# A change to a kernel

A Trainium2 kernel in Tile for eight cores. Each change is traced through the code before it is run; then its result is given, and at the end why.

## The inputs

From the reference program:

~~~python
D_MODEL = 1024
BATCH = 1
SEQ = 512
DEPTH = 1
GRID_W = 64
HEAD_DIM = 64
N_Q_HEADS = 8
N_KV_HEADS = 2
Q_PER_KV = N_Q_HEADS // N_KV_HEADS
ATTN_WIDTH = N_Q_HEADS * HEAD_DIM
KV_WIDTH = N_KV_HEADS * HEAD_DIM
Q_BLOCK = 128
ROPE_THETA = 10000.0
AXIAL_DIM = HEAD_DIM // 2
SSD_D_INNER = D_MODEL
SSD_HEADDIM = 64
SSD_HEADS = SSD_D_INNER // SSD_HEADDIM
SSD_GROUPS = 2
SSD_HEADS_PER_GROUP = SSD_HEADS // SSD_GROUPS
SSD_STATE = 128
CONV_K = 5
CHUNK = 128
CONV_CH = SSD_D_INNER + 2 * SSD_GROUPS * SSD_STATE
N_BRANCH = 2
D_FF = ((8 * D_MODEL // 3 + 255) // 256) * 256
EPS = 1e-6
IN_SPLITS = (ATTN_WIDTH, KV_WIDTH, KV_WIDTH, SSD_D_INNER, CONV_CH, 2 * SSD_HEADS, N_BRANCH * D_MODEL)
D_IN_PROJ = sum(IN_SPLITS)
kernel_name = "hybrid_gqa_ssd_gated_sandwich_block"
_drawn_inputs = setup_float32
def setup_float32(seed: int = 0) -> dict:
    key = jax.random.key(0)
    ks = jax.random.split(key, 24)
    L = DEPTH
    nrm = lambda k, shape, fan_in: jax.random.normal(k, shape, jnp.float32) * fan_in ** -0.5
    gain = lambda k, shape: 1.0 + 0.05 * jax.random.normal(k, shape, jnp.float32)
    dt0 = jnp.exp(jax.random.uniform(ks[6], (2, L, SSD_HEADS), jnp.float32, math.log(1e-3), math.log(1e-1)))
    dt_bias = dt0 + jnp.log(-jnp.expm1(-dt0))
    a_log = jnp.log(jax.random.uniform(ks[7], (2, L, SSD_HEADS), jnp.float32, 1.0, 16.0))
    return {
        "x": jax.random.normal(ks[0], (BATCH, SEQ, D_MODEL), jnp.float32),
        "w_in": nrm(ks[1], (L, D_MODEL, D_IN_PROJ), D_MODEL),
        "q_norm": gain(ks[2], (L, HEAD_DIM)),
        "k_norm": gain(ks[3], (L, HEAD_DIM)),
        "conv_w": nrm(ks[4], (L, CONV_K, CONV_CH), CONV_K),
        "conv_b": 0.02 * jax.random.normal(ks[5], (L, CONV_CH), jnp.float32),
        "dt_bias_f": dt_bias[0],
        "dt_bias_b": dt_bias[1],
        "a_log_f": a_log[0],
        "a_log_b": a_log[1],
        "d_skip": 1.0 + 0.1 * jax.random.normal(ks[8], (L, SSD_HEADS), jnp.float32),
        "ssd_norm": gain(ks[9], (L, SSD_D_INNER)),
        "w_attn_proj": nrm(ks[10], (L, ATTN_WIDTH, D_MODEL), ATTN_WIDTH),
        "w_ssd_proj": nrm(ks[11], (L, SSD_D_INNER, D_MODEL), SSD_D_INNER),
        "w_out": nrm(ks[12], (L, D_MODEL, D_MODEL), D_MODEL),
        "norm1_pre": gain(ks[13], (L, D_MODEL)),
        "norm1_post": gain(ks[14], (L, D_MODEL)),
        "norm2_pre": gain(ks[15], (L, D_MODEL)),
        "norm2_post": gain(ks[16], (L, D_MODEL)),
        "w_gate_up": nrm(ks[17], (L, D_MODEL, 2 * D_FF), D_MODEL),
        "w_down": nrm(ks[18], (L, D_FF, D_MODEL), D_FF),
    }
def setup_float32(seed=0):
    import zlib
    import numpy as np
    out = dict(_drawn_inputs(seed))
    spreads = {}
    factors = {'q_norm': 8.0, 'k_norm': 8.0, 'conv_b': 2.845}
    for name, (base, spread) in spreads.items():
        noise = np.random.default_rng([zlib.crc32(name.encode()), seed]).standard_normal(out[name].shape)
        drawn = base * np.exp(spread * noise) if base else spread * noise
        out[name] = __import__('jax').numpy.asarray(drawn.astype(out[name].dtype))
    for name, factor in factors.items():
        out[name] = (out[name] * factor).astype(out[name].dtype)
    return out
def setup_inputs():
    return {k: jnp.asarray(v).astype(jnp.bfloat16) for k, v in setup_float32(0).items()}
~~~

## The kernel

This version passes the check below.

~~~python
from contextlib import ExitStack
import numpy as np
import ml_dtypes
import concourse.bass as bass
from concourse import mybir
F32 = mybir.dt.float32
BF = mybir.dt.bfloat16
ALU = mybir.AluOpType
ACT = mybir.ActivationFunctionType
AX = mybir.AxisListType
GROUPS = [list(range(8))]
EPS = 1e-6
def input_shard_spec():
    return {}
def _consts():
    p = np.arange(128)
    mf = (p[:, None] <= p[None, :]).astype(float)
    mb = (p[:, None] >= p[None, :]).astype(float)
    sel = np.zeros((128, 4, 128))
    for h in range(4):
        sel[h * 3:h * 3 + 3, h, :] = 1.0
    inv = 10000.0 ** (-np.arange(0, 32, 2, dtype=np.float32) / 32)
    ang = np.zeros((128, 4, 2, 16), np.float32)
    for b in range(4):
        t = b * 128 + p
        ang[:, b, 0] = (t // 64).astype(np.float32)[:, None] * inv
        ang[:, b, 1] = (t % 64).astype(np.float32)[:, None] * inv
    cb = np.concatenate([np.eye(128), np.ones((128, 128)), mf, mb, 1e30 * (1 - mf), 1e30 * (1 - mb),
                         sel.reshape(128, 512)], axis=1)
    cf = np.concatenate([np.cos(ang).reshape(128, 128), np.sin(ang).reshape(128, 128)], axis=1).astype(np.float32)
    return cb.astype(ml_dtypes.bfloat16), cf
def kernel(tc, ins, outs):
    nc = tc.nc
    pe, dve, act, pool, sp = nc.tensor, nc.vector, nc.scalar, nc.gpsimd, nc.sync
    cb_np, cf_np = _consts()
    cb_d = nc.inline_tensor(cb_np, name="const_bf")
    cf_d = nc.inline_tensor(cf_np, name="const_f32")
    pid = nc.partition_id()
    grp = pid // 4
    x = ins["x"][0]
    w_in = ins["w_in"][0]
    out = outs[0][0]
    with (ExitStack() as stack, tc.sbuf_pool(name="sb", bufs=1) as sb, tc.psum_pool(name="ps", bufs=8) as ps,
          tc.manual_schedule(engines={mybir.EngineType.Activation, mybir.EngineType.PE,
                                      mybir.EngineType.DVE, mybir.EngineType.Pool,
                                      mybir.EngineType.SP})):
        def T(shape, dt, name, tag=None):
            return sb.tile(shape, dt, name=name, tag=tag or name)
        def P(shape=(128, 512), dt=F32, tag="bank"):
            return ps.tile(list(shape), dt, name=tag, tag=tag, bufs=6 if tag == "bank" else 2)
        def A():
            return P(tag="acc")
        rga = T([128, 8, 64], BF, "rga")
        rgs = T([128, 8, 64], BF, "rgs")
        ry = T([128, 8, 64], BF, "ry")
        ra = T([128, 8, 64], BF, "ra")
        hall = [T([128, 8, 2, 64], BF, f"hall{j}") for j in range(4)]
        rpart = [T([128, 8, 2 if j < 3 else 1, 64], BF, f"rpart{j}") for j in range(5)]
        rbc = [T([128, 8, 64], BF, f"rbc{j}") for j in range(2)]
        rout = [T([128, 8, 256], BF, f"rout{j}") for j in range(2)]
        shared = [rga, rgs, ry, ra] + hall + rpart + rout + rbc
        def tmp(name):
            return sb.tile([128, 512], F32, name=name, tag="tmp", bufs=4)
        zero = T([128, 512], BF, "zero")
        dve.memset(zero[:], 0.0)
        def warm(n):
            b = P()
            for _ in range(n):
                pe.matmul(b[:], lhsT=zero[:, 0:128], rhs=zero[:], start=True, stop=True)
        pr = T([64, 128], BF, "pr")
        prn = T([32, 128], BF, "prn")
        dve.memset(pr[32:64, :], 0.0)
        xs = [T([128, 1024], BF, f"x{t}", f"big{t}") for t in range(4)]
        for t in range(4):
            sp.dma_start(out=xs[t][:], in_=x[t * 128:(t + 1) * 128, :])
            if t == 0:
                sp.dma_start(out=pr[0:8, :], in_=ins["norm1_pre"][0].rearrange("(a b) -> a b", b=128))
        cb = T([128, 1280], BF, "cb")
        cf = T([128, 256], F32, "cf")
        pool.dma_start(out=cb[:, 0:256], in_=cb_d[:, 0:256])
        gqk = T([128, 2, 64], BF, "gqk")
        pool.dma_start(out=gqk[:, 0, :], in_=ins["q_norm"][0].partition_broadcast(128))
        pool.dma_start(out=gqk[:, 1, :], in_=ins["k_norm"][0].partition_broadcast(128))
        pool.dma_start(out=cf[:], in_=cf_d[:, :])
        p4 = T([128, 2, 4], BF, "p4")
        for j, nm in ((1, "a_log"), (0, "dt_bias")):
            for k, d in enumerate(["f", "b"]):
                pool.dma_start(out=p4[:, j, 2 * k:2 * k + 2],
                               in_=ins[f"{nm}_{d}"][0, bass.ds(pid * 2, 2)].partition_broadcast(128))
        cw, cbias = ins["conv_w"][0], ins["conv_b"]
        act.preload_act_table_set("natural_log_exp_and_others")
        act.dma_start(out=pr[38:58, :], in_=cw[:, 1024:1536].rearrange("t (c p) -> t c p", p=128))
        act.dma_start(out=pr[58:62, :], in_=cbias[0, 1024:1536].rearrange("(c p) -> c p", p=128))
        dsk = T([128, 1], BF, "dsk")
        for h in range(2):
            pool.dma_start(out=dsk[h * 64:(h + 1) * 64, :],
                           in_=ins["d_skip"][0, bass.ds(pid * 2 + h, 1)].partition_broadcast(64))
        def wcols(tile, dst, off, n, eng=sp):
            eng.dma_start(out=tile[:, :, dst:dst + n],
                          in_=w_in[:, bass.ds(off, n)].rearrange("(k p) c -> p k c", p=128))
        wt = T([128, 8, 196], BF, "wt")
        wx = T([128, 8, 128], BF, "wx")
        wBC = T([128, 8, 512], BF, "wBC")
        wz = T([128, 8, 128], BF, "wz")
        wga = T([128, 8, 128], BF, "wga")
        wgs = T([128, 8, 128], BF, "wgs")
        sp.dma_start(out=pr[32:37, :], in_=cw[:, bass.ds(pid * 128, 128)])
        sp.dma_start(out=pr[37:38, :], in_=cbias[:, bass.ds(pid * 128, 128)])
        wcols(wt, 0, pid * 64, 64)
        wcols(wt, 64, 512 + grp * 64, 64)
        wcols(wt, 128, 640 + grp * 64, 64)
        wcols(wt, 192, 3328 + pid * 2, 2)
        wcols(wt, 194, 3344 + pid * 2, 2)
        wcols(wBC, 0, 2816, 512)
        wcols(wx, 0, 1792 + pid * 128, 128)
        sp.dma_start(out=cb[:, 256:1280], in_=cb_d[:, 256:1280])
        for j, nm in enumerate(["norm1_post", "norm2_pre", "norm2_post", "ssd_norm"]):
            sp.dma_start(out=prn[8 * j:8 * j + 8, :], in_=ins[nm][0].rearrange("(a b) -> a b", b=128))
        wcols(wz, 0, 768 + pid * 128, 128)
        wcols(wga, 0, 3360 + pid * 128, 128)
        wcols(wgs, 0, 4384 + pid * 128, 128)
        wap = T([128, 8, 512], BF, "wap")
        wsp = T([128, 8, 1024], BF, "wsp")
        wo = T([128, 8, 1024], BF, "wo")
        wg = T([128, 8, 352], BF, "wg")
        wu = T([128, 8, 352], BF, "wu")
        wd = T([128, 3, 1024], BF, "wd")
        xo = T([64, 1024], BF, "xo")
        hold = T([1, 4], BF, "hold")
        def load_proj(after):
            sp.dma_start(out=hold[:, 0:2], in_=after)
            for j in range(2):
                sp.dma_start(out=wap[64 * j:64 * j + 64], in_=ins["w_attn_proj"][0][:, 512 * j:512 * j + 512]
                              .rearrange("(k p) c -> p k c", p=64))
            sp.dma_start(out=xo[:], in_=x[bass.ds(pid * 64, 64), :])
            sp.dma_start(out=wsp[:], in_=ins["w_ssd_proj"][0].rearrange("(k p) c -> p k c", p=128))
            sp.dma_start(out=wo[:], in_=ins["w_out"][0].rearrange("(k p) c -> p k c", p=128))
        def load_ffn(after):
            sp.dma_start(out=hold[:, 2:4], in_=after)
            wgu = ins["w_gate_up"][0]
            sp.dma_start(out=wg[:], in_=wgu[:, bass.ds(pid * 352, 352)].rearrange("(k p) c -> p k c", p=128))
            sp.dma_start(out=wu[:], in_=wgu[:, bass.ds(2816 + pid * 352, 352)].rearrange("(k p) c -> p k c", p=128))
            wdn = ins["w_down"][0]
            sp.dma_start(out=wd[:, 0:2, :],
                          in_=wdn[bass.ds(pid * 352, 256), :].rearrange("(k p) c -> p k c", p=128))
            sp.dma_start(out=wd[0:96, 2, :], in_=wdn[bass.ds(pid * 352 + 256, 96), :])
            for h in range(2):
                sp.dma_start(out=gpost[64 * h:64 * h + 64, :],
                              in_=ins["norm2_post"][0][512 * h:512 * h + 512].partition_broadcast(64))
        gpost = T([128, 512], BF, "gpost")
        ident, ones, triF, triB, bigF, bigB = (cb[:, i * 128:(i + 1) * 128] for i in range(6))
        sel = cb[0:12, 768:1280].rearrange("p (h m) -> p h m", h=4)
        cosv, sinv = (cf[:, 128 * i:128 + 128 * i].rearrange("p (b a i) -> p b a i", b=4, a=2)
                      for i in range(2))
        mhalf = T([128, 4], F32, "mhalf")
        dve.memset(mhalf[:], -0.5)
        epst = T([128, 1], F32, "epst")
        dve.memset(epst[:], EPS)
        LNEXP, SILU, EXP = "natural_log_exp_and_others", "silu_and_others", "exp_and_others"
        def rsqrt(dst, src, scale, n):
            v = sb.tile([128, 64], F32, name="rsq", tag="rsq", bufs=4)
            act.activation(v[:, 0:n], src, ACT.Ln, scale=scale, bias=epst[:])
            act.activation(dst, v[:, 0:n], ACT.Exp, scale=-0.5)
        gq = T([128, 2, 64], F32, "gq")
        pool.tensor_copy(gq[:, 0, :], gqk[:, 0, :])
        pool.tensor_scalar(gq[:, 1, :], gqk[:, 1, :], 8.0, None, ALU.mult)
        cosg = T([128, 4, 2, 64], F32, "cosg")
        sing = T([128, 4, 2, 64], F32, "sing")
        for j in range(2):
            cv, sv = (t[:, :, j, :].rearrange("p b (a h i) -> p b a h i", a=2, h=2) for t in (cosg, sing))
            gv = gq[:, j, :].rearrange("p (a h i) -> p a h i", a=2, h=2)
            for h in range(2):
                gb = [gv[:, :, q, :].unsqueeze(1).broadcast_to([128, 4, 2, 16]) for q in range(2)]
                pool.tensor_tensor(cv[:, :, :, h, :], cosv, gb[h], ALU.mult)
                pool.tensor_tensor(sv[:, :, :, h, :], sinv, gb[1 - h], ALU.mult)
        ea = T([128, 4], F32, "ea")
        ssq = T([128, 4, 2], F32, "ssq")
        sst = T([128, 4], F32, "sst")
        rst = T([128, 4], F32, "rst")
        drs = T([128, 4, 128], BF, "drs")
        warm(10)
        def squares(t):
            scr = tmp("scr")[:].bitcast(BF)
            act.activation(scr[:, 0:512], xs[t][:, 0:512], ACT.Square, accum_out=ssq[:, t, 0:1])
            dve.scalar_tensor_tensor(scr[:, 512:1024], xs[t][:, 512:1024], 1.0, xs[t][:, 512:1024],
                                     ALU.mult, ALU.mult, accum_out=ssq[:, t, 1:2])
        def scales(p):
            q = slice(2 * p, 2 * p + 2)
            dve.tensor_tensor(sst[:, q], ssq[:, q, 0], ssq[:, q, 1], ALU.add)
            rsqrt(rst[:, q], sst[:, q], 1.0 / 1024, 2)
        def diags(p):
            for t in (2 * p, 2 * p + 1):
                dve.tensor_scalar(drs[:, t, :], ident, rst[:, t:t + 1], None, ALU.mult)
        squares(0)
        squares(1)
        scales(0)
        squares(2)
        diags(0)
        g1 = T([128, 8], F32, "g1")
        tp2 = P((128, 40), BF)
        pe.transpose(tp2[:, 0:8], pr[0:8, :], ident[0:8, 0:8])
        dve.tensor_copy(g1[:], tp2[:, 0:8])
        xT = T([128, 8, 516], BF, "xT")
        dve.memset(xT[:, :, 0:2], 0.0)
        dve.memset(xT[:, :, 514:516], 0.0)
        xb = [P() for _ in range(4)] + [P(), P(), A(), A()]
        def xbank(p, k):
            return xb[4 * p + k // 2][:, (k % 2) * 256:(k % 2) * 256 + 256]
        def flip_x(p):
            for k in range(8):
                for t in range(2):
                    pe.matmul(xbank(p, k)[:, t * 128:(t + 1) * 128], lhsT=xs[2 * p + t][:, k * 128:(k + 1) * 128],
                              rhs=drs[:, 2 * p + t, :], start=True, stop=True)
        def evac_x(p, ks):
            n = slice(256 * p + 2, 256 * p + 258)
            for k in ks:
                if k % 4 < 2:
                    dve.tensor_scalar(xT[:, k, n], xbank(p, k), g1[:, k:k + 1], None, ALU.mult)
                else:
                    act.activation(xT[:, k, n], xbank(p, k), ACT.Copy, scale=g1[:, k:k + 1])
        flip_x(0)
        for _ in range(4):
            pe.matmul(xb[4][:], lhsT=zero[:, 0:128], rhs=zero[:], start=True, stop=True)
        squares(3)
        scales(1)
        evac_x(0, range(4))
        diags(1)
        evac_x(0, range(4, 8))
        flip_x(1)
        prT = T([128, 32], F32, "prT")
        tpp = tp2[:, 8:40]
        pe.transpose(tpp, pr[32:64, :], ident[32:64, 32:64])
        dve.tensor_scalar(prT[:], tpp, 0.5, None, ALU.mult)
        diagbc = T([128, 20, 128], BF, "diagbc")
        for t in range(3):
            pool.tensor_tensor(diagbc[:, 4 * t:4 * t + 4, :], ident.unsqueeze(1).broadcast_to([128, 4, 128]),
                               prT[:, 6 + 4 * t:10 + 4 * t].unsqueeze(2).broadcast_to([128, 4, 128]), ALU.mult)
        def act_diags(a, b):
            for i in range(a, b):
                act.activation(diagbc[:, i, :], ident, ACT.Copy, scale=prT[:, 6 + i:7 + i])
        evac_x(1, range(8))
        xh = T([128, 8, 68], BF, "xh")
        dve.tensor_copy(xh[:], xT[:, :, bass.ds(pid * 64, 68)])
        act.activation(ea[:], p4[:, 1, :], ACT.Exp)
        act_diags(12, 15)
        dskf = T([128, 1], F32, "dskf")
        v1 = T([128, 4, 64], BF, "v1")
        dtr = T([128, 4, 4], F32, "dtr")
        stk = T([128, 4, 384], BF, "stk")
        qb = []
        for hb in range(2):
            bk = P()
            v = bk[:, 0:392].rearrange("p (b c) -> p b c", b=2)
            for b in range(2):
                n = (2 * hb + b) * 128 + 2
                for k in range(8):
                    pe.matmul(v[:, b, :], lhsT=xT[:, k, n:n + 128], rhs=wt[:, k, :], start=(k == 0), stop=(k == 7))
            qb.append(v)
        cc = stack.enter_context(tc.collective(replica_groups=GROUPS, shared_outs=[t[:] for t in shared], sems=16))
        A2A = "R P S F -> S P R F"
        H, R_ = [], []
        def rstd(hb):
            rs = T([128, 2, 2], F32, f"rs{hb}")
            v = T([128, 2, 2], F32, f"rv{hb}")
            pool.tensor_scalar(v[:], H[hb][1][:], 64 * EPS, None, ALU.add)
            pool.tensor_tensor(rs[:], v[:], mhalf[:].rearrange("p (b j) -> p b j", b=2), ALU.pow)
            return rs
        def sumsq(hb):
            dve.tensor_reduce(H[hb][1][:], H[hb][5][:], AX.X, ALU.add)
        for hb in range(2):
            v = qb[hb]
            bs = slice(2 * hb, 2 * hb + 2)
            sq = T([128, 2, 2, 64], F32, f"sq{hb}")
            qkv = v[:, :, 0:128].rearrange("p b (j d) -> p b j d", j=2)
            act.activation(sq[:], qkv, ACT.Square)
            if hb == 0:
                act_diags(15, 20)
            t1 = T([128, 2, 2, 64], F32, f"qc{hb}")
            t2 = T([128, 2, 128], F32, f"qs{hb}")
            dve.tensor_tensor(dtr[:, bs, :], v[:, :, 192:196], p4[:, 0:1, :].broadcast_to([128, 2, 4]), ALU.add)
            dve.tensor_tensor(t1[:], qkv, cosg[:, bs], ALU.mult)
            rv, ov, gv = (t.rearrange("p b (a h i) -> p b a h i", a=4, h=2)
                          for t in (v[:, :, 0:128], t2[:], sing[:, bs].rearrange("p b j d -> p b (j d)")))
            H.append((bs, T([128, 2, 2], F32, f"ss{hb}"), t1, t2, ov, sq))
            if hb == 1:
                sumsq(1)
                R_.append(rstd(1))
            for h in range(2):
                dve.tensor_tensor(ov[:, :, :, h, :], rv[:, :, :, 1 - h, :], gv[:, :, :, h, :], ALU.mult)
            if hb == 0:
                sumsq(0)
                R_.append(rstd(0))
                diag = T([128, 5, 128], BF, "diag")
                for j in range(5):
                    dve.tensor_scalar(diag[:, j, :], ident, prT[:, j:j + 1], None, ALU.mult)
        def proj(w, b=None):
            b = b or P()
            for k in range(8):
                pe.matmul(b[:], lhsT=w[:, k, :], rhs=xT[:, k, 2:514], start=(k == 0), stop=(k == 7))
            return b
        bcp = P((128, 272))
        bcv = bcp[:].rearrange("p (c f) -> p c f", c=4)
        for c in range(4):
            for k in range(8):
                pe.matmul(bcv[:, 2 * (c % 2) + c // 2, :], lhsT=wBC[:, k, c * 128:(c + 1) * 128], rhs=xh[:, k, :],
                          start=(k == 0), stop=(k == 7))
        dt = T([128, 4, 4], F32, "dt")
        dta = T([128, 4, 4], F32, "dta")
        lndt = T([128, 4, 4], F32, "lndt")
        adt = T([128, 4, 4], F32, "adt")
        def combine(hb):
            bs, ss, t1, t2, ov, sq = H[hb]
            for h in range(2):
                dve.tensor_tensor(ov[:, :, :, h, :], t1[:].rearrange("p b j (a h i) -> p b (j a) h i", a=2, h=2)[:, :, :, h, :],
                                  ov[:, :, :, h, :], ALU.subtract if h == 0 else ALU.add)
        ubc = T([128, 4, 68], BF, "ubc")
        act.activation(dta[:], dtr[:], ACT.Abs)
        act.activation(ubc[:], bcv, ACT.Copy)
        act.activation(dta[:], dta[:], ACT.Exp, scale=-1.0)
        act.activation(dta[:], dta[:], ACT.Ln, bias=1.0)
        dve.scalar_tensor_tensor(dt[:], dtr[:], 0.0, dta[:], ALU.max, ALU.add)
        dve.tensor_scalar(lndt[:], dt[:], 1e-37, None, ALU.max)
        act.activation(lndt[:], lndt[:], ACT.Ln)
        act.preload_act_table_set(EXP)
        for hb in range(2):
            act.activation(v1[:, 2 * hb:2 * hb + 2, :], qb[hb][:, :, 128:192], ACT.Copy)
        combine(0)
        cbc = P((128, 256))
        ccv = cbc[:].rearrange("p (c f) -> p c f", c=4)
        for c in range(4):
            for t in range(5):
                d = 2 * (c % 2) + c // 2
                pe.matmul(ccv[:, d, :], lhsT=diagbc[:, 4 * t + c, :], rhs=ubc[:, d, t:t + 64],
                          start=(t == 0), stop=(t == 4))
        def split3(eng, src, nm):
            a3 = T([128, 4, 4, 3], BF, nm)
            r = [src] + [T([128, 4, 4], F32, f"{nm}r{i}") for i in range(2)]
            for i in range(3):
                eng.tensor_copy(a3[:, :, :, i], r[i][:])
                if i < 2:
                    eng.tensor_tensor(r[i + 1][:], r[i][:], a3[:, :, :, i], ALU.subtract)
            return a3
        pool.tensor_tensor(adt[:], dt[:], ea[:].unsqueeze(1).broadcast_to([128, 4, 4]), ALU.mult)
        d3 = split3(pool, adt, "d3")
        def qk_hi(hb):
            bs, ss, t1, t2, ov, sq = H[hb]
            qf = T([128, 2, 2, 64], F32, f"qf{hb}")
            dve.tensor_tensor(qf[:], t2[:].rearrange("p b (j d) -> p b j d", j=2),
                              R_[hb][:].unsqueeze(3).broadcast_to([128, 2, 2, 64]), ALU.mult)
            sv = stk[:, bs, :].rearrange("p b (j c d) -> p b j c d", j=3, c=2)
            return sv, qf
        def hi_copies(sv, qf):
            act.activation(sv[:, :, 0:3:2, 0, :], qf[:], ACT.Copy)
            act.activation(sv[:, :, 0, 1, :], qf[:, :, 0, :], ACT.Copy)
        def qk_lo(sv, qf):
            dve.tensor_tensor(sv[:, :, 1, :, :], qf[:, :, 0:1, :].broadcast_to([128, 2, 2, 64]), sv[:, :, 0, :, :],
                              ALU.subtract)
            dve.tensor_tensor(sv[:, :, 2, 1, :], qf[:, :, 1, :], sv[:, :, 2, 0, :], ALU.subtract)
        Q = [qk_hi(0)]
        pool.tensor_copy(dskf[:], dsk[:])
        ddsk = T([128, 128], BF, "ddsk")
        pool.tensor_scalar(ddsk[:], ident, dskf[:], None, ALU.mult)
        tbc = T([128, 4, 64], F32, "tbc")
        thbc = T([128, 4, 64], F32, "thbc")
        dve.tensor_tensor(tbc[:].rearrange("p (g j) f -> p g j f", g=2), ccv.rearrange("p (g j) f -> p g j f", g=2),
                          prT[:, 26:30].rearrange("p (j g) -> p g j", g=2).unsqueeze(3).broadcast_to([128, 2, 2, 64]),
                          ALU.add)
        act.activation(thbc[:], tbc[:], ACT.Tanh)
        combine(1)
        Q.append(qk_hi(1))
        sbc = T([128, 8, 2, 64], BF, "sbc")
        sb4 = sbc[:].rearrange("p (g q) j f -> p g q (j f)", g=2)
        th_, t_ = (t[:].rearrange("p (g j) f -> p g (j f)", g=2) for t in (thbc, tbc))
        dve.scalar_tensor_tensor(sb4[:, :, 0, :], th_, 1.0, t_, ALU.add, ALU.mult)
        dve.tensor_copy(sb4[:, :, 1:4, :], sb4[:, :, 0:1, :].broadcast_to([128, 2, 3, 128]))
        inc = sum(cc.remote_dma_broadcast_einops(rbc[j][:], sbc[:, :, j, :], remote_sem=cc.sems[15], rearrange=A2A)
                  for j in range(2))
        cc.wait_inc(cc.sems[15], inc, acquire=[t[:] for t in rbc])
        load_proj(sbc[0:1, 7, 0, 0:2])
        hi_copies(*Q[0])
        apos = T([128, 4, 4], F32, "apos")
        adts = T([128, 4, 4], F32, "adts")
        R = T([12, 512], BF, "R")
        abig = [T([128, 4, 128], F32, f"abig{c}", ["wx", "cosg", "sing", None][c]) for c in range(4)]
        def cumsums():
            cs = P()
            csv = cs[:, 0:48].rearrange("p (b h c) -> p b h c", b=4, h=4)
            for d, tri in ((0, triF), (1, triB)):
                h = slice(2 * d, 2 * d + 2)
                pe.matmul(csv[:, :, h, :], lhsT=tri, rhs=d3[:, :, h, :], start=True, stop=False)
                for j in range(1, 4) if d else range(3):
                    o_, n = (slice(0, j), j) if d else (slice(j + 1, 4), 3 - j)
                    pe.matmul(csv[:, o_, h, :], lhsT=ones, rhs=d3[:, j:j + 1, h, :].broadcast_to([128, n, 2, 3]),
                              start=False, stop=(j == 2 + d))
            dve.tensor_reduce(apos[:], csv, AX.X, ALU.add)
            pool.tensor_tensor(adts[:], apos[:], lndt[:], ALU.add)
            a3 = split3(pool, apos, "a3")
            return a3
        ux = T([128, 516], BF, "ux")
        pool.memset(ux[:, 0:2], 0.0)
        pool.memset(ux[:, 514:516], 0.0)
        bx = proj(wx)
        a3 = cumsums()
        hi_copies(*Q[1])
        act.activation(ux[:, 2:514], bx[:], ACT.Copy)
        for q in Q:
            qk_lo(*q)
        xc = A()
        zb = A()
        def z_proj(ks):
            for k in ks:
                pe.matmul(zb[:], lhsT=wz[:, k, :], rhs=xT[:, k, 2:514], start=(k == 0), stop=(k == 7))
        z_proj(range(4))
        for tap in range(5):
            pe.matmul(xc[:], lhsT=diag[:, tap, :], rhs=ux[:, tap:tap + 512], start=(tap == 0), stop=(tap == 4))
        tx, thx = tmp("tx"), tmp("thx")
        act.activation(tx[:], xc[:], ACT.Identity, bias=prT[:, 5:6])
        for c in (0, 2):
            pool.tensor_tensor(abig[c][:], (bigB if c >= 2 else bigF).unsqueeze(1).broadcast_to([128, 4, 128]),
                               adts[:, :, c].unsqueeze(2).broadcast_to([128, 4, 128]), ALU.subtract)
        qs = [P((128, 512), BF) for _ in range(3)]
        for b in range(4):
            n = slice(b * 128, b * 128 + 128)
            pe.transpose(qs[0][:, n], stk[:, b, 0:128], ident)
            pe.transpose(qs[1][:, n], stk[:, b, 256:384], ident)
            pe.transpose(qs[2][:, n], stk[:, b, 128:256], ident)
        QQ = T([128, 512], BF, "QQ")
        KK = T([128, 512], BF, "KK")
        QL = T([128, 512], BF, "QL")
        act.activation(KK[:], qs[1][:], ACT.Copy)
        dve.tensor_copy(QQ[:], qs[0][:])
        dve.tensor_copy(QL[:], qs[2][:])
        act.activation(thx[:], tx[:], ACT.Tanh)
        xcT = T([128, 512], BF, "xcT")
        pool.tensor_scalar(thx[:], thx[:], 1.0, None, ALU.add)
        pool.tensor_tensor(xcT[:], thx[:], tx[:], ALU.mult)
        for c in (1, 3):
            pool.tensor_tensor(abig[c][:], (bigB if c >= 2 else bigF).unsqueeze(1).broadcast_to([128, 4, 128]),
                               adts[:, :, c].unsqueeze(2).broadcast_to([128, 4, 128]), ALU.subtract)
        def rows(a3):
            rT = P((12, 512), BF)
            for b in range(4):
                pe.transpose(rT[:, b * 128:(b + 1) * 128], a3[:, b, :, :].rearrange("p h s -> p (h s)"), ident)
            dve.tensor_copy(R[:], rT[:])
        pbs = [None] * 4
        ptT = [None] * 4
        def score(b):
            n = slice(b * 128, b * 128 + 128)
            s = P()
            pe.matmul(s[:], lhsT=QQ[:, n], rhs=KK[:], start=True, stop=False)
            pe.matmul(s[:], lhsT=QL[:, n], rhs=KK[:], start=False, stop=True)
            negm = T([128, 1], F32, f"negm{b}")
            dve.tensor_reduce(negm[:], s[:], AX.X, ALU.max, negate=True)
            pb = T([128, 512], BF, f"pb{b}")
            psum = T([128, 1], F32, f"psum{b}")
            pbs[b] = pb, psum, s, negm
        def score_exp(b):
            pb, psum, s, negm = pbs[b]
            act.activation(pb[:], s[:], ACT.Exp, bias=negm[:], accum_out=psum[:])
        def soft(b):
            pb, psum = pbs[b][0:2]
            dve.reciprocal(psum[:], psum[:])
            pool.tensor_tensor(pb[:], pb[:], psum[:].broadcast_to([128, 512]), ALU.mult)
        def flip(b):
            pt_ = P((128, 1024), BF)
            for i in range(2):
                for c in range(4):
                    n = 512 * i + 128 * c
                    pe.transpose(pt_[:, n:n + 128], pbs[b + i][0][:, c * 128:(c + 1) * 128], ident)
                pT = ptT[b + i] = T([128, 512], BF, f"pT{b + i}")
                dve.tensor_copy(pT[:], pt_[:, 512 * i:512 * i + 512])
        def pv(b):
            for c in range(4):
                pe.matmul(o[0:64, b * 128:b * 128 + 128], lhsT=v1[:, c, :], rhs=ptT[b][:, c * 128:(c + 1) * 128],
                          start=(c == 0), stop=(c == 3))
        if True:
            rows(a3)
            CBs = []
            for b in range(4):
                s = P()
                pe.matmul(s[:], lhsT=rbc[0][:, 2 * b:2 * b + 2, :].rearrange("p r f -> p (r f)"),
                          rhs=rbc[1][:].rearrange("p r f -> p (r f)"), start=True, stop=True)
                t = T([128, 512], BF, f"CB{b}")
                if b % 2 == 1:
                    act.activation(t[:], s[:], ACT.Copy)
                else:
                    dve.tensor_copy(t[:], s[:])
                CBs.append(t)
            def decay(h):
                banks = []
                for d in (0, 1):
                    c = 2 * d + h
                    al = P()
                    pe.matmul(al[:], lhsT=sel[:, c, :], rhs=R[:], start=True, stop=True)
                    df = tmp("df")
                    dve.tensor_tensor(df[:], al[:], abig[c][:].rearrange("p b l -> p (b l)"), ALU.add)
                    banks.append((al, df))
                return banks
            banks0 = decay(0)
            score(0)
            score(1)
            score(2)
            score(3)
            def decays(h, banks, E):
                (bf, df), (bb, db) = banks
                ef = T([128, 512], BF, f"ef{h}", ("tbc", "thbc")[h])
                dg = E[:].rearrange("p (b f) -> p b f", b=4)[:, :, 0:128]
                def diagonal():
                    act.activation(dg, db[:].rearrange("p (b l) -> p b l", b=4), ACT.Exp, scale=-1.0)
                    act.activation(ef[:], df[:], ACT.Exp, scale=-1.0)
                    if not h:
                        add()
                def add():
                    dve.tensor_tensor(dg, dg, ef[:].rearrange("p (b l) -> p b l", b=4), ALU.add)
                if h:
                    diagonal()
                for b in range(4):
                    n = 128 * b
                    e = E[:, 512 * b:512 * b + 512]
                    if b > 0:
                        act.activation(e[:, 0:n], bb[:, 0:n], ACT.Exp, scale=-1.0, bias=adts[:, b, 2 + h:3 + h])
                    if b < 3:
                        act.activation(e[:, n + 128:512], bf[:, n + 128:512], ACT.Exp, scale=-1.0,
                                       bias=adts[:, b, h:h + 1])
                    if b == 1 and not h:
                        diagonal()
                return add
            def products(h, E):
                ms = []
                for b in range(4):
                    m = sb.tile([128, 512], BF, name="m", tag="m", bufs=4)
                    dve.tensor_tensor(m[:], E[:, 512 * b:512 * b + 512], CBs[b][:], ALU.mult)
                    ms.append(m)
                return ms
            def mix(h, ms):
                for b in range(4):
                    pe.matmul(y[64 * h:64 * h + 64, :], lhsT=xd[:, b * 128 + h * 64:b * 128 + h * 64 + 64], rhs=ms[b][:],
                              start=False, stop=(b == 3))
            def gate_act(i, b, dst):
                th = T([128, 512], BF, f"th{i}")
                act.activation(th[:], b[:], ACT.Tanh, scale=0.5)
                g = T([128, 8, 64], BF, f"g{i}")
                dve.tensor_scalar(g[:].rearrange("p s f -> p (s f)"), th[:], 0.5, 0.5, ALU.mult, ALU.add)
                inc = cc.remote_dma_broadcast_einops(dst[:], g[:], remote_sem=cc.sems[i], rearrange=A2A)
                cc.wait_inc(cc.sems[i], inc, acquire=[dst[:]])
                return g
            E0, E1 = (T([128, 2560], BF, f"E{h}", ("diagbc", "wBC")[h]) for h in range(2))
            decays(0, banks0, E0)
            z_proj(range(4, 8))
            thz = tmp("thz")
            act.activation(thz[:], zb[:], ACT.Tanh, scale=0.5)
            sz = T([128, 512], BF, "sz")
            for b in range(4):
                score_exp(b)
            ga_ = proj(wga, A())
            ms = products(0, E0)
            dve.scalar_tensor_tensor(sz[:], thz[:], 1.0, zb[:], ALU.add, ALU.mult)
            banks1 = decay(1)
            xp = P((128, 512), BF)
            for b in range(4):
                pe.transpose(xp[:, b * 128:(b + 1) * 128], xcT[:, b * 128:(b + 1) * 128], ident)
            xd = T([128, 512], BF, "xd")
            dve.tensor_copy(xd[:], xp[:])
            for b in range(4):
                soft(b)
            id32 = T([128, 128], F32, "id32")
            pool.tensor_copy(id32[:], ident)
            fold = T([128, 128], F32, "fold")
            pool.tensor_copy(fold[:], ident)
            for h in range(2):
                q = slice(64 * h, 64 * h + 64)
                pool.tensor_copy(fold[q, 64 - 64 * h:128 - 64 * h], ident[q, q])
            add1 = decays(1, banks1, E1)
            y = A()
            pe.matmul(y[:], lhsT=ddsk[:], rhs=xcT[:], start=True, stop=False)
            mix(0, ms)
            flip(0)
            gs_ = proj(wgs)
            add1()
            mix(1, products(1, E1))
            yz = T([128, 8, 64], BF, "yz", "stk")
            dve.scalar_tensor_tensor(yz[:].rearrange("p s f -> p (s f)"), y[:], 0.5, sz[:], ALU.mult, ALU.mult)
            inc = cc.remote_dma_broadcast_einops(ry[:], yz[:], remote_sem=cc.sems[3], rearrange=A2A)
            cc.wait_inc(cc.sems[3], inc, acquire=[ry[:]])
            gate_act(0, ga_, rga)
            load_ffn(gate_act(1, gs_, rgs)[0:1, 0, 0:2])
            flip(2)
            o = A()
            for b in range(4):
                pv(b)
            ao = T([64, 8, 64], BF, "ao")
            act.activation(ao[:].rearrange("p s f -> p (s f)"), o[0:64, :], ACT.Copy)
            inc = sum(cc.remote_dma_broadcast_einops(ra[64 * j:64 * j + 64], ao[:], remote_sem=cc.sems[2],
                                                     rearrange=A2A) for j in range(2))
            cc.wait_inc(cc.sems[2], inc, acquire=[ra[:]])
            def wide(t):
                return t[:].rearrange("p s f -> p (s f)")
            xoT = T([128, 8, 64], BF, "xoT", "pT1")
            tpx = P((128, 512), BF)
            for k in range(8):
                pe.transpose(tpx[:, k * 64:(k + 1) * 64], xo[:, k * 128:(k + 1) * 128], ident[0:64, 0:64])
            gT = T([128, 32], F32, "gT")
            gTb = T([128, 32], BF, "gTb")
            tpg = P((128, 32), BF)
            pe.transpose(tpg[:], prn[:], ident[0:32, 0:32])
            dve.tensor_copy(wide(xoT), tpx[:])
            dve.tensor_copy(gT[:], tpg[:])
            dve.tensor_copy(gTb[:], tpg[:])
            aps = [None, None]
            def attn_proj():
                aps[:] = [P(), P()]
                for c in range(4):
                    for k in range(8):
                        for h in range(2):
                            p_ = slice(64 * h, 64 * h + 64)
                            pe.matmul(aps[h][:, c * 64:(c + 1) * 64], lhsT=wap[p_, k, c * 128:c * 128 + 128],
                                      rhs=ra[p_, k, :], start=(k == 0), stop=(k == 7))
            attn_proj()
            def rsums(b, src, k):
                pe.matmul(b[:, 0:64], lhsT=ones, rhs=src[:, k, :], start=(k == 0), stop=(k == 7))
            def rstd_of(b, nm):
                rb = T([128, 64], BF, f"rstdb{nm}")
                rsqrt(rb[:], b[:, 0:64], 1.0 / 1024, 64)
                return rb[:].unsqueeze(1)
            def gain(c, h, src=None):
                c = c - 8 + 4 * h
                return (src or gT)[:, c:c + 4].unsqueeze(2).broadcast_to([128, 4, 64])
            def bank4(b):
                return b[:, 0:256].rearrange("p (s f) -> p s f", s=4)
            def bank3(b):
                return b[:].rearrange("p (s f) -> p s f", s=8)
            def half_(t, h):
                return t[:, 4 * h:4 * h + 4, :]
            def project(w, rhs, h, b=None, cs=range(4)):
                b = b or P()
                for c in cs:
                    for k in range(8):
                        pe.matmul(b[:, c * 64:(c + 1) * 64], lhsT=w[:, k, (4 * h + c) * 128:(4 * h + c) * 128 + 128],
                                  rhs=rhs[:, k, :], start=(k == 0), stop=(k == 7))
                return b
            B4 = [128, 4, 64]
            m1 = T([128, 8, 64], BF, "m1", "qc0")
            warm(1)
            y2 = T([128, 8, 64], BF, "y2", "QQ")
            ryg = T([128, 8, 64], BF, "ryg", "KK")
            gsr = T([128, 8, 64], BF, "gsr", "pT0")
            m2 = T([128, 8, 64], BF, "m2", "qc1")
            mx = T([128, 8, 64], BF, "mx", "qs0")
            wos = [A(), P()]
            for b in wos:
                pe.matmul(b[:, 0:256], lhsT=zero[:, 0:128], rhs=zero[:, 0:256], start=True, stop=False)
            def ssd_out(q):
                b = P((128, 128))
                for c in range(2):
                    for k in range(8):
                        n = (2 * q + c) * 128
                        pe.matmul(b[:, c * 64:(c + 1) * 64], lhsT=wsp[:, k, n:n + 128], rhs=ryg[:, k, :],
                                  start=(k == 0), stop=(k == 7))
                return b
            def mixed(q, b):
                cs = slice(2 * q, 2 * q + 2)
                dve.tensor_tensor(m2[:, cs, :], b[:].rearrange("p (s f) -> p s f", s=2), gsr[:, cs, :], ALU.mult)
                dve.tensor_tensor(mx[:, cs, :], m1[:, cs, :], m2[:, cs, :], ALU.add)
            def out_proj(q):
                for c in range(8):
                    for k in (2 * q, 2 * q + 1):
                        pe.matmul(wos[c // 4][:, (c % 4) * 64:(c % 4) * 64 + 64], lhsT=wo[:, k, c * 128:(c + 1) * 128],
                                  rhs=mx[:, k, :], start=False, stop=(k == 7 and c % 4 == 3))
            for h in range(2):
                act.activation(half_(y2, h), half_(ry, h), ACT.Square)
            act.preload_act_table_set(LNEXP)
            for h in range(2):
                dve.tensor_tensor(half_(ryg, h), half_(ry, h), gain(32, h, gTb), ALU.mult)
            for h in range(2):
                dve.tensor_tensor(half_(m1, h), bank4(aps[h]), half_(rga, h), ALU.mult)
            b = P()
            for k in range(8):
                rsums(b, y2, k)
            rsd = rstd_of(b, "s")
            sps = [ssd_out(0)]
            for h in range(2):
                dve.tensor_tensor(half_(gsr, h), half_(rgs, h), rsd.broadcast_to(B4), ALU.mult)
            mixed(0, sps[0])
            mixed(1, ssd_out(1))
            mixed(2, ssd_out(2))
            out_proj(0)
            mixed(3, ssd_out(3))
            out_proj(1)
            out_proj(2)
            out_proj(3)
            s1 = T([128, 8, 64], BF, "s1", "qs1")
            wg1 = tmp("wg1")[:].rearrange("p (s f) -> p s f", s=8)
            b = A()
            for h in range(2):
                act.activation(half_(s1, h), bank4(wos[h]), ACT.Square)
                dve.tensor_tensor(half_(wg1, h), bank4(wos[h]), gain(8, h), ALU.mult)
            for k in range(8):
                rsums(b, s1, k)
            rr = rstd_of(b, "1").broadcast_to(B4)
            warm(5)
            x1 = T([128, 8, 64], F32, "x1r", "sing")
            s2 = T([128, 8, 64], BF, "s2", "qf0")
            xg = T([128, 8, 64], BF, "xg", "sq1")
            b = A()
            for h in range(2):
                dve.tensor_tensor(half_(wg1, h), half_(wg1, h), rr, ALU.mult)
                dve.tensor_tensor(half_(x1, h), half_(wg1, h), half_(xoT, h), ALU.add)
                act.activation(half_(s2, h), half_(x1, h), ACT.Square)
                for k in range(4 * h, 4 * h + 4):
                    rsums(b, s2, k)
            for h in range(2):
                dve.tensor_tensor(half_(xg, h), half_(x1, h), gain(16, h), ALU.mult)
            rr = rstd_of(b, "2").broadcast_to([128, 2, 64])
            x1t = T([128, 512], F32, "x1t", "abig3")
            xb_ = A()
            for c in range(8):
                q = slice(64 * (c // 4), 64 * (c // 4) + 64)
                pe.matmul(xb_[q, (c % 4) * 128:(c % 4) * 128 + 128], lhsT=x1[:, c, :], rhs=id32[:], start=True, stop=True)
            warm(4)
            h2 = [T([128, 2, 64], BF, f"h2{j}") for j in range(4)]
            for j in range(4):
                dve.tensor_tensor(h2[j][:], xg[:, 2 * j:2 * j + 2, :], rr, ALU.mult)
                inc = cc.remote_dma_broadcast_einops(
                    hall[j][:].rearrange("p r k f -> p r (k f)"), h2[j][:].rearrange("p k f -> p (k f)"),
                    remote_sem=cc.sems[4 + j], repeat="R P F -> S P R F")
                cc.wait_inc(cc.sems[4 + j], inc, acquire=[hall[j][:]])
            dve.tensor_copy(x1t[:], xb_[:])
            act.preload_act_table_set(SILU)
            gu = [P() for _ in range(6)]
            def gate_up(k, m):
                n = 128 if m < 2 else 96
                for q, w in ((0, wg), (3, wu)):
                    pe.matmul(gu[q + m][0:n, :], lhsT=w[:, k, m * 128:m * 128 + n], rhs=hall[k // 2][:, :, k % 2, :],
                              start=(k == 0), stop=(k == 7))
            fa = T([128, 3, 512], BF, "fa", "stk")
            for k in range(5):
                for m in range(3):
                    gate_up(k, m)
            for m in range(3):
                for k in range(5, 8):
                    gate_up(k, m)
                n = 128 if m < 2 else 96
                sg = T([128, 512], BF, f"sg{m}", f"pb{m}")
                act.activation(sg[0:n, :], gu[m][0:n, :], ACT.Silu)
                dve.tensor_tensor(fa[0:n, m, :], gu[3 + m][0:n, :], sg[0:n, :], ALU.mult)
            act.preload_act_table_set(LNEXP)
            pt = [T([128, 8, 2, 64], BF, f"pt{j}", f"big{j}") for j in range(3)]
            pt += [T([128, 8, 1, 64], BF, f"pt{j}", ["th0", "th1"][j - 3]) for j in (3, 4)]
            def down(bk, c, m):
                n = 128 if m < 2 else 96
                pe.matmul(bk[:], lhsT=wd[0:n, m, c * 128:(c + 1) * 128], rhs=fa[0:n, m, :],
                          start=(m == 0), stop=(m == 2))
            dbs = [A(), A()] + [P() for _ in range(6)]
            pieces = [(0, 4), (1, 5), (2, 6), (3,), (7,)]
            cs_ = [c for p in pieces for c in p]
            order = ([(0, 0), (4, 0), (0, 1), (4, 1), (1, 0), (5, 0), (0, 2), (4, 2), (1, 1), (5, 1), (1, 2), (5, 2)]
                     + [(c, m) for c in cs_[4:] for m in range(3)])
            bank_of = dict(zip(cs_, dbs))
            for c, m in order:
                down(bank_of[c], c, m)
                if m < 2:
                    continue
                j = next(j for j, p in enumerate(pieces) if c in p)
                i = pieces[j].index(c)
                dst = pt[j][:, :, i, :]
                if cs_.index(c) % 2 == 0 or c == 7:
                    act.activation(dst, bank3(bank_of[c]), ACT.Copy)
                else:
                    dve.tensor_copy(dst, bank3(bank_of[c]))
                if i == len(pieces[j]) - 1:
                    inc = cc.remote_dma_broadcast_einops(
                        rpart[j][:].rearrange("p r k f -> p r (k f)"), pt[j][:].rearrange("p s k f -> p s (k f)"),
                        remote_sem=cc.sems[8 + j], rearrange=A2A)
                    cc.wait_inc(cc.sems[8 + j], inc, acquire=[rpart[j][:]])
            ssp = T([128, 4], F32, "ssp")
            dead = T([128, 512], BF, "dead", "qf1")
            fg = tmp("fg")
            tot = A()
            col = [None] * 4
            for j, p in enumerate(pieces):
                for i, c in enumerate(p):
                    q = slice(64 * (c // 4), 64 * (c // 4) + 64)
                    n = slice((c % 4) * 128, (c % 4) * 128 + 128)
                    f = col[c % 4] = col[c % 4] or P((128, 128))
                    for r in range(8):
                        pe.matmul(f[q, :], lhsT=rpart[j][:, r, i, :], rhs=ident, start=(r == 0), stop=(r == 7))
                if j == 3:
                    continue
                k = min(j, 3)
                n = slice(k * 128, k * 128 + 128)
                act.activation(dead[:, n], col[k][:], ACT.Square, accum_out=ssp[:, k:k + 1])
                dve.tensor_tensor(fg[:, n], col[k][:], gpost[:, n], ALU.mult)
                if k:
                    pe.matmul(tot[:, 0:1], lhsT=fold[:], rhs=ssp[:, k - 1:k], start=(k == 1), stop=False)
            pe.matmul(tot[:, 0:1], lhsT=fold[:], rhs=ssp[:, 3:4], start=False, stop=True)
            rr = T([128, 1], F32, "rrf")
            rsqrt(rr[:], tot[:, 0:1], 1.0 / 1024, 1)
            fo = T([128, 512], BF, "fo", "pT2")
            for j in range(2):
                n = slice(256 * j, 256 * j + 256)
                dve.scalar_tensor_tensor(fo[:, n], fg[:, n], rr[:], x1t[:, n], ALU.mult, ALU.add)
                inc = cc.remote_dma_broadcast_einops(rout[j][:], fo[:, n], remote_sem=cc.sems[13 + j],
                                                     repeat="R P F -> S P R F")
                cc.wait_inc(cc.sems[13 + j], inc, acquire=[rout[j][:]])
                for h in range(2):
                    (sp if h == 0 else act).dma_start(
                        out=out[:, 512 * h + 256 * j:512 * h + 256 * j + 256].rearrange("(r p) f -> p r f", p=64),
                        in_=rout[j][64 * h:64 * h + 64])
~~~

## The check

Each version is built for the chip and then run in the instruction-level simulator with its race detector on. The run must end, and the outputs must be finite and agree with the reference within bounds. A version can fail by a data race, a semaphore race, a deadlock, NaN or inf, wrong values, a read of memory that it has not written, or a refusal by the build. The simulator fills memory that was never written with NaN and refuses most reads of bytes that still belong to an earlier tile. Tile gives a tile its slot at its first write; tiles of one tag take their slots in the order in which the code first writes them, while other ready work may be reordered; a deadlock over slots is found when the kernel is built.

## Change 1, to the kernel above

~~~diff
--- before.py
+++ after.py
@@ -467,6 +467,7 @@
                 for c in range(4):
                     n = 512 * i + 128 * c
                     pe.transpose(pt_[:, n:n + 128], pbs[b + i][0][:, c * 128:(c + 1) * 128], ident)
+            for i in range(2):
                 pT = ptT[b + i] = T([128, 512], BF, f"pT{b + i}")
                 dve.tensor_copy(pT[:], pt_[:, 512 * i:512 * i + 512])
         def pv(b):
@@ -555,14 +556,16 @@
             ga_ = proj(wga, A())
             ms = products(0, E0)
             dve.scalar_tensor_tensor(sz[:], thz[:], 1.0, zb[:], ALU.add, ALU.mult)
+            soft(0)
+            soft(1)
             banks1 = decay(1)
             xp = P((128, 512), BF)
             for b in range(4):
                 pe.transpose(xp[:, b * 128:(b + 1) * 128], xcT[:, b * 128:(b + 1) * 128], ident)
+            soft(2)
+            soft(3)
             xd = T([128, 512], BF, "xd")
             dve.tensor_copy(xd[:], xp[:])
-            for b in range(4):
-                soft(b)
             id32 = T([128, 128], F32, "id32")
             pool.tensor_copy(id32[:], ident)
             fold = T([128, 128], F32, "fold")
@@ -575,24 +578,26 @@
             pe.matmul(y[:], lhsT=ddsk[:], rhs=xcT[:], start=True, stop=False)
             mix(0, ms)
             flip(0)
-            gs_ = proj(wgs)
-            add1()
-            mix(1, products(1, E1))
-            yz = T([128, 8, 64], BF, "yz", "stk")
-            dve.scalar_tensor_tensor(yz[:].rearrange("p s f -> p (s f)"), y[:], 0.5, sz[:], ALU.mult, ALU.mult)
-            inc = cc.remote_dma_broadcast_einops(ry[:], yz[:], remote_sem=cc.sems[3], rearrange=A2A)
-            cc.wait_inc(cc.sems[3], inc, acquire=[ry[:]])
-            gate_act(0, ga_, rga)
-            load_ffn(gate_act(1, gs_, rgs)[0:1, 0, 0:2])
             flip(2)
+            gs_ = P()
+            def gs_proj(ks):
+                for k in ks:
+                    pe.matmul(gs_[:], lhsT=wgs[:, k, :], rhs=xT[:, k, 2:514], start=(k == 0), stop=(k == 7))
+            gs_proj(range(4))
             o = A()
             for b in range(4):
                 pv(b)
+            add1()
+            mix(1, products(1, E1))
             ao = T([64, 8, 64], BF, "ao")
             act.activation(ao[:].rearrange("p s f -> p (s f)"), o[0:64, :], ACT.Copy)
             inc = sum(cc.remote_dma_broadcast_einops(ra[64 * j:64 * j + 64], ao[:], remote_sem=cc.sems[2],
                                                      rearrange=A2A) for j in range(2))
             cc.wait_inc(cc.sems[2], inc, acquire=[ra[:]])
+            yz = T([128, 8, 64], BF, "yz", "stk")
+            dve.scalar_tensor_tensor(yz[:].rearrange("p s f -> p (s f)"), y[:], 0.5, sz[:], ALU.mult, ALU.mult)
+            inc = cc.remote_dma_broadcast_einops(ry[:], yz[:], remote_sem=cc.sems[3], rearrange=A2A)
+            cc.wait_inc(cc.sems[3], inc, acquire=[ry[:]])
             def wide(t):
                 return t[:].rearrange("p s f -> p (s f)")
             xoT = T([128, 8, 64], BF, "xoT", "pT1")
@@ -615,6 +620,9 @@
                             p_ = slice(64 * h, 64 * h + 64)
                             pe.matmul(aps[h][:, c * 64:(c + 1) * 64], lhsT=wap[p_, k, c * 128:c * 128 + 128],
                                       rhs=ra[p_, k, :], start=(k == 0), stop=(k == 7))
+            gs_proj(range(4, 8))
+            load_ffn(gate_act(1, gs_, rgs)[0:1, 0, 0:2])
+            gate_act(0, ga_, rga)
             attn_proj()
             def rsums(b, src, k):
                 pe.matmul(b[:, 0:64], lhsT=ones, rhs=src[:, k, :], start=(k == 0), stop=(k == 7))
~~~

### Trace

**Step 1. Hunks in diff order.**
- `flip(b)`: one i/c loop becomes two, so all eight transposes into `pt_` come before the two copies. Touches `pt_` (tag bank), `pT0`..`pT3`.
- `soft` calls: `soft(0)`, `soft(1)` move ahead of `decay(1)`, and `soft(2)`, `soft(3)` ahead of the `xd` copy. Touches `psum{b}`, `pb{b}`, DVE and Pool order.
- Large hunk: `flip(2)` moves up. `gs_` becomes a bare `P()` whose matmuls are split 0..3 and 4..7. `o = A()` and the `pv` loop move before `add1()` and `mix(1, ...)`. The `ao` send moves before `yz` and its send. Both `gate_act` calls leave this place. Touches tags acc and bank, sems 0 to 3.
- Last hunk: `gs_proj(range(4, 8))`, then `load_ffn(gate_act(1, ...))`, then `gate_act(0, ga_, rga)`, all just before `attn_proj()`.

**Step 2. `flip`.** `pt_ = P((128, 1024), BF)` is 2048 bytes per partition, one bank. For i=0 the columns are n=0,128,256,384; for i=1 they are 512..896. The copies read `512 * i:512 * i + 512`, all of it written. The transposes now precede both copies, so PE and DVE meet in that bank less often than before. `pbs[b + i][0]` is set for 0 to 3. For b=2 it fills `ptT[2]`, `ptT[3]`. This hunk is sound.

**Step 3. `soft`.** Does `psum` exist before its reciprocal? `score_exp(b)` writes it through `accum_out=psum[:]`, and the loop over four `score_exp` calls stands before `ga_ = proj(wga, A())`, so it precedes `soft(0)` in the code. Could DVE waiting on ACT here close a cycle? The ACT work ahead of `score_exp(1)` is `decays(0, banks0, E0)` and `thz`. Those need `df`, which DVE has already been given, and `zb`, which PE finishes before. The exps need the scores, which are complete. `soft` then finishes without needing anything later. For `decay(1)`, the two `al` tiles need bank slots; the four scores hold four of six until the exps, so two are available. No cycle here.

**Step 4. Split `gs_` group.** k=0 has `start`, k=7 has `stop`, with `pv`, `mix` and transposes in between. `gs_` is one 2 KiB bank tile of its own, and no other tile shares a live bank. The skill page on PSUM says `first_mm` clears bits only over the bank containing the output, so other groups cannot clear these bits. `wgs` and `xT` are loaded long before and are not overwritten by a tag. The values are safe.

**Step 5. Bank-tag slots.** Around the move: `pt_` of `flip(0)`, `pt_` of `flip(2)`, `gs_`, then `tpx`, `tpg`, and finally `aps[0]`, `aps[1]`. The two `pt_` are freed by DVE copies. At `attn_proj` the live ones are at most `gs_`, `tpx`, `tpg` and two more: five of six. The bank tag is not exhausted.

**Step 6. Acc-tag slots.** `bufs=6 if tag == "bank" else 2` gives acc two slots. First writes in code order: `xb[6]`, `xb[7]`, `xc`, `zb`, `ga_`, `y`, `o`, later `wos[0]`.
- `xb[6]`, `xb[7]` are read by `evac_x(1, range(8))` and are free.
- `xc` and `zb` take the two slots. `xc` is last read by `act.activation(tx[:], xc[:], ...)`, so `ga_` takes its slot.
- `zb` is last read by the `sz` instruction `dve.scalar_tensor_tensor(sz[:], thz[:], 1.0, zb[:], ...)`. `y` takes its slot at `pe.matmul(y[:], lhsT=ddsk[:], ...)`.
- `o` is first written by `pv(0)`, k-index c=0. It needs `ga_` or `y` released.

Who releases them after the change?
- `ga_`: its only reader is `act.activation(th[:], b[:], ACT.Tanh, scale=0.5)` in `gate_act(0, ga_, rga)`. That call now stands after the `ao` activation, and after `gate_act(1, ...)`.
- `y`: its last write is in `mix(1, products(1, E1))` and its last read is in `yz`. Both now stand after the `pv` loop.

In the earlier text, `mix(1)`, `yz` and both `gate_act` calls precede `o = A()`, so both slots had been released before `pv(0)`.

**Step 7. Is there a way round the cycle?** The context is opened with `tc.manual_schedule(engines={Activation, PE, DVE, Pool, SP})`, naming all five engines, which is read here as each engine taking its instructions as written. Under that reading:
- PE reaches `pv(0)` and waits for an acc slot. `mix(1)` and `gs_proj(range(4, 8))` sit behind it on PE.
- DVE can do `add1()` and `products(1, E1)`, but `yz` needs `mix(1)`, which PE has not issued. So `y` stays live.
- ACT finishes `decays(1, ...)` and reaches `ao`, which reads `o[0:64, :]`. `o` does not exist yet, so ACT stops there.
- Behind `ao` on ACT are `th1`, reading `gs_`, itself unfinished because k=4..7 sit behind `pv` on PE, and then `th0`, the reader of `ga_`.

The chain through `ga_` is `pv(0)` → slot of `ga_` → `th0` → `th1` and `ao` ahead of it → `pv`. The chain through `y` is `pv(0)` → slot of `y` → `yz` → `mix(1)` → PE order behind `pv(0)`. Both close on themselves.

Could reordering save it? `th0` depends only on `ga_`, complete early, and a scheduler free to hoist it ahead of `ao` would release the slot. The manual schedule names Activation, so such freedom is not apparent. The body of `manual_schedule` is not printed. The `y` path cannot release its slot without moving `mix(1)` past `pv` on PE, which that schedule equally names.

**Step 8. Remaining places.**
- `xoT` under tag `pT1` is written after `pv` has used `ptT[1]`; the tag orders it.
- `yz` under `stk` follows the q/k transposes of `stk`.
- Sems 0, 1, 2 and 3 each still have one send set and one wait, with `acquire` on their own destination. `rga` is read at `m1`, and `rgs` at `gsr`, both after the moved `gate_act` calls. `ra` is acquired before `attn_proj`, and `ry` before `y2`.
- `load_ffn` still follows `gpost`'s definition, and its weights are read only much later.

No fault of value or race shows in these.

**Step 9. Weighing.** The deciding point is `o = A()` with `bufs` of 2 while `ga_` and `y` are both live, and both of their releases are written behind instructions that need `o`. This does not depend on timing, only on engine order as written, and a slot cycle is found at the build. The one doubt is whether the builder would lift the `ga_` tanh over `ao`. The forecast is a deadlock over the acc slots.

Verdict before the run: it deadlocks (chance of passing: 6 in 100).

### Result

The version deadlocked.

~~~text
concourse.bass_interp.DeadlockException: Deadlock detected!
Tile acc_776 (needed by I-777, InstMatmult from kernel.py::475) is waiting for a slot of tag 'acc' (without tag= or offset=, a tile's tag is its name) of pool 'ps' (bufs=2); all of that tag's slots are held by acc_683, acc_739.
If the tiles on a line above must be live at the same time, raise bufs= for their tag or give some of them another tag.
Core 0, ins I-778, InstMatmult from kernel.py::475 deadlocked waiting for instruction I-777, InstMatmult from kernel.py::475 to start in instruction I-778
Core 0, ins I-779, InstMatmult from kernel.py::475 deadlocked waiting for instruction I-778, InstMatmult from kernel.py::475 to start in instruction I-779
Core 0, ins I-784, InstMatmult from kernel.py::475 deadlocked waiting for instruction I-783, InstMatmult from kernels/tile_own_2
~~~

## Trying a fix

Steps 6 and 7 found this: acc_776 is `o`, needed by I-777 in `pv`, and the holders acc_683 and acc_739 are likely `ga_` and `y`. The repair must give `o` a slot that waits on nothing behind `pv`; `P()` does so and keeps the new order.

~~~diff
--- before.py
+++ after.py
@@ -585,5 +585,5 @@
                     pe.matmul(gs_[:], lhsT=wgs[:, k, :], rhs=xT[:, k, 2:514], start=(k == 0), stop=(k == 7))
             gs_proj(range(4))
-            o = A()
+            o = P()
             for b in range(4):
                 pv(b)
~~~

As a bank tile, `o` no longer waits for `th0` or `yz`. Its bank predecessors are read by DVE copies written earlier, and `ao` releases it. PSUM stays at eight banks. The risk is the bank count: `gs_`, `o`, `tpx`, `tpg` and both `aps` tiles make six of six even if none were released. `wos[0]` can follow `y`, which `yz` frees. No other cycle appears, though a fault hidden in the reordered sends remains possible. Chance of passing: 91 in 100.

The patched version passed the check.

The pass confirms that a bank slot for `o` breaks the cycle, and that the reordering then runs; the patched version was not run on a chip. It cures the fault, gives up no part of the change and leaves less spare room under the bank tag. The forecast's "read by DVE copies" is false: DVE adds and ACT exps read the `al` banks, and the last reads of the scores are ACT exps.

## Why change 1 failed

A tile's first write waits until a slot of its tag is free, so the last reader of some holder has to be able to run without the new tile. The check states when a slot is given, and the code gives `acc` two. In the first kernel `mix(1, ...)`, `yz` and both `gate_act` calls stood before `o = A()`, so nothing that released a slot stood behind `pv(0)`.

On a chip. The build stops while the instructions are being ordered, so no program exists and nothing reaches a chip.

The trace in hindsight. The forecast was right, and by the real cause: the release chains in steps 6 and 7 hold.

Step 6 has one false detail. It lists first writes as "`xc`, `zb`", but `z_proj(range(4))` is written before the tap loop that first writes `xc`, so the order is `zb`, `xc`. The outcome is unchanged, since `xc` is still the one released first and `ga_` takes its slot.

Step 7 rested on the unprinted body of `manual_schedule`. The result settles that doubt: the Tanh of `ga_` was not lifted over the `ao` Copy. The trace named no second fault, and the pass of the patched version shows none.

To carry over. When a kernel with a manual schedule moves the first write of a PSUM tile ahead of other work, count the tag's slots there and check that the last reader of some slot holder can run without the new tile. That covers everything the reader waits for, on any engine: `yz` stands on DVE behind nothing that reads `o`, but it needs `mix(1)`, which stands behind `pv` on PE.
